# A change to a kernel

A Trainium2 kernel in raw Bass. Each change is traced through the code before it is run; then its result is given, and at the end why.

## The inputs

From the reference program:

~~~python
D_MODEL = 1024
BATCH = 1
SEQ = 512
DEPTH = 2
CHUNK = 64
RMS_EPS = 1e-6
S5_WIDTH = 512
S5_GROUP_CH = 16
S5_GROUPS = S5_WIDTH // S5_GROUP_CH
S5_STATE = 64
ML_HEADS = 4
ML_HEAD_DIM = 128
ML_WIDTH = ML_HEADS * ML_HEAD_DIM
ML_CONV = 4
AB_IN = S5_WIDTH + 3 * ML_WIDTH
AB_OUT = S5_WIDTH + ML_WIDTH
SWA_Q_HEADS = 16
SWA_KV_HEADS = 2
SWA_GROUP = SWA_Q_HEADS // SWA_KV_HEADS
SWA_HEAD_DIM = 64
SWA_WINDOW = 128
SWA_WIN_CHUNKS = SWA_WINDOW // CHUNK
SWA_QKV = (SWA_Q_HEADS + 2 * SWA_KV_HEADS) * SWA_HEAD_DIM
N_REL_BUCKETS = 32
REL_MAX_DIST = 128
D_FF = 2816
FFN_CONV = 3
N_EVEN = (DEPTH + 1) // 2
N_ODD = DEPTH // 2
kernel_name = 'hybrid_s5_mlstm_swa_convffn'
~~~

The reference program's inputs, by name, type and shape:

~~~text
x: float32 [1, 512, 1024]
rel_bias: float32 [32, 16]
norm_mix_g: float32 [2, 1024]
norm_ffn_g: float32 [2, 1024]
norm_final_g: float32 [1024]
ffn_w_up: float32 [2, 1024, 5632]
ffn_conv_w: float32 [2, 3, 2816]
ffn_conv_b: float32 [2, 2816]
ffn_w_down: float32 [2, 2816, 1024]
ab_w_in: float32 [1, 1024, 2048]
s5_log_dt: float32 [1, 32]
s5_a_re: float32 [1, 32, 64]
s5_a_im: float32 [1, 32, 64]
s5_b_re: float32 [1, 32, 64, 16]
s5_b_im: float32 [1, 32, 64, 16]
s5_c_re: float32 [1, 32, 16, 64]
s5_c_im: float32 [1, 32, 16, 64]
s5_d: float32 [1, 512]
s5_w_glu: float32 [1, 512, 512]
ml_conv_w: float32 [1, 4, 512]
ml_conv_b: float32 [1, 512]
ml_w_q: float32 [1, 4, 128, 128]
ml_w_k: float32 [1, 4, 128, 128]
ml_w_gates: float32 [1, 1536, 8]
ml_b_gates: float32 [1, 8]
ml_norm_g: float32 [1, 512]
ab_w_out: float32 [1, 1024, 1024]
swa_w_qkv: float32 [1, 1024, 1280]
swa_b_qkv: float32 [1, 1280]
swa_sinks: float32 [1, 16]
swa_w_o: float32 [1, 1024, 1024]
~~~

## The kernel

This version passes the check below. Parts that the changes do not touch are left out, as marked.

~~~python
from contextlib import ExitStack
import numpy as np
import concourse.bass as bass
from concourse import mybir
P = 128
SEQ = 512
DM = 1024
KB = DM // P
D_FF = 2816
FJ = D_FF // P
HEADS = 4
SB = SEQ // P
GROUPS, GCH, STATE = 32, 16, 64
PAIRS = GROUPS // 2
CH = P // GCH
NCH = SEQ // CH
SUP = 8
# ... lines 18 to 23 stand in the diff
T_DN = [T_UP[0] + 2 * FJ, T_UP[1] + 2 * FJ]
T_QKV = T_DN[0] + 3 * KB
NQKV = 11
T_WO = T_QKV + NQKV
T_END = T_DN[1] + 3 * KB
# ... lines 29 to 31 left out
O_DN = [O_UP[0] + 2 * FJ, O_UP[1] + 2 * FJ]
# ... lines 33 to 35 left out
RAWS, RING = 2, 4
COLS = {}
# ... lines 38 to 44 left out
NCOL = sum(w for _, w in COLS.values())
def used_count(t):
    return t + 1 if t < T_QK else t + 1 - 3
class Steps:
    def __init__(self, sem):
        self.sem, self.n, self.i, self.per = sem, 0, None, 0
    def up(self, ins):
        ins.then_inc(self.sem, 1)
        self.n += 1
    def value(self):
        return self.n if self.i is None else self.i * self.per + self.n
# ... lines 56 to 60 left out
def build(nc, wstream, xT, params, bc, consts, band, outT, u_scratch, y_scratch):
# ... lines 62 to 64 left out
    def sem(name):
        return ctx.enter_context(nc.semaphore(name))
    top = [nc.sbuf_base + (-nc.sbuf_base) % 64]
    def at(name, shape, offset, dt=f32):
        return nc.alloc_sbuf_tensor_at(name, shape, dt, offset=offset)
# ... lines 70 to 78 left out
    xn_at = top[0]
    xhi = sb("xhi", [P, KB, SEQ], f32r)
    xlo = sb("xlo", [P, KB, SEQ], f32r)
    con = sb("con", [P, 2, P])
    ident, tri = con[:, 0, :], con[:, 1, :]
    ones = sb("ones", [P, P])
    mean_w = sb("mean_w", [P, P])
    rstd = sb("rstd", [P, SEQ])
    sq = sb("sq", [P, 2, SEQ])
    ssum_at = top[0]
    ssum = sb("ssum", [P, SEQ])
    prm = sb("prm", [P, NCOL + 1])
    def col(name, j=0, parts=P):
        o = COLS[name][0] + j
        return prm[0:parts, o:o + 1]
    def cols(name, parts=P):
        o, n = COLS[name]
        return prm[0:parts, o:o + n]
    base = top[0]
    end = nc.sbuf_usable_end
    def plan(*items, start=base):
        o, out = start, []
        for name, shape, dt in items:
            out.append(at(name, shape, o, dt))
            o += size(shape)
        assert o <= end, (items[0][0], o - end)
        return out
# ... lines 106 to 111 left out
    F2 = [P, PAIRS, P]
    (fre, fim, gre, gim, m1re, m1im, uc, uperm, xchi, xclo, sigo, xs, ksb) = plan(
        ("fre", F2, f32), ("fim", F2, f32), ("gre", F2, f32), ("gim", F2, f32),
        ("m1re", F2, f32), ("m1im", F2, f32), ("uc", [P, GROUPS, NCH], f32), ("uperm", [P, 4, SEQ], f32),
        ("xchi", [P, 4, SEQ], f32r), ("xclo", [P, 4, SEQ], f32r), ("sigo", [P, 4, SEQ], f32),
        ("xs", [P, 2, PAIRS, NCH + 1], f32), ("ksb", [P, GCH, GROUPS], f32))
    o0 = base + 6 * size(F2) + 3 * 8192
    toep = at("toep", [P, CH, GCH, GROUPS], base + 2 * size(F2))
    xin = at("xin", [P, KB, SEQ], base + 4 * size(F2))
    qT = at("qT", [P, HEADS, SEQ], base + 4 * size(F2))
    kT = at("kT", [P, HEADS, SEQ], base + 5 * size(F2))
    vT = at("vT", [P, HEADS, SEQ], base + 6 * size(F2) + 8192)
    vtok = at("vtok", [P, HEADS, SB, P], base + 6 * size(F2) + 16384)
    yaf = at("yaf", [P, 4, SEQ], base + 6 * size(F2) + 16384)
# ... lines 126 to 134 stand in the diff
    s5x_at = tail + 4096 + 2112 + 4096 + 4096 + 2560
    q_re, q_im = plan(("q_re", [P, SUP, PAIRS], f32), ("q_im", [P, SUP, PAIRS], f32),
                      start=s5x_at)
# ... lines 138 to 145 stand in the diff
    arow = at("arow", [HEADS, SEQ], xn_at + 15 * 2048)
    nmrow = at("nmrow", [HEADS, 2, SEQ], ssum_at - 4096)
    (aq, akd, avT, vwin, bandsb, sbuf2, pbuf, ptb, obuf, st) = plan(
        ("aq", [P, 8, SEQ], f32), ("akd", [P, 2, WIN + SEQ], f32), ("avT", [P, WIN + SEQ], f32),
        ("vwin", [P, NC, P], f32), ("bandsb", [P, 8, P], f32), ("sbuf2", [P, 2, SEQ], f32),
        ("pbuf", [P, 2, SEQ], f32), ("ptb", [P, 2, SEQ], f32), ("obuf", [P, 8, SEQ], f32), ("st", [P, 2, 8, 4], f32))
    assert base + 16384 + 2 * 2304 + 2304 + 4096 + 4096 + 12288 + 16384 + 256 <= h_at
    outb = at("outb", [P, KB, SEQ], base)
    bank = [ctx.enter_context(nc.psum_tensor(f"bank{b}", [P, SEQ], f32)) for b in range(8)]
    raw_in = [sem(f"raw_in{s}") for s in range(RAWS)]
    hi_done, lo_done = sem("hi_done"), sem("lo_done")
    tile_used = sem("tile_used")
    out_freed = sem("out_freed")
    params_in, x_in, band_in = sem("params_in"), sem("x_in"), sem("band_in")
    consts_set = sem("consts_set")
    pads_set = sem("pads_set")
    sq_done, acc_done = sem("sq_done"), sem("acc_done")
    sum_clear = sem("sum_clear")
    mean_done, rstd_done, rms_done = sem("mean_done"), sem("rstd_done"), sem("rms_done")
    h_done = sem("h_done")
    xhi_done, xlo_done = sem("xhi_done"), sem("xlo_done")
    dve_step, act_step, pool_step = sem("dve_step"), sem("act_step"), sem("pool_step")
    conv_done, silu_done, a_done, ahi_done, alo_done = (sem(n) for n in (
        "conv_done", "silu_done", "a_done", "ahi_done", "alo_done"))
    u_saved, u_back = sem("u_saved"), sem("u_back")
    s5_recip, prep_done = sem("s5_recip"), sem("prep_done")
    ybhi_done, oahi_done, oalo_done = sem("ybhi_done"), sem("oahi_done"), sem("oalo_done")
    yahi_done = sem("yahi_done")
    mconv_done, xcf_done, xchi_done, xclo_done = (sem(n) for n in ("mconv_done", "xcf_done", "xchi_done", "xclo_done"))
    o_scaled, sigo_done = sem("o_scaled"), sem("sigo_done")
    dt_done, g_built, f_built, lam_sq = sem("dt_done"), sem("g_built"), sem("f_built"), sem("lam_sq")
    k_ready, k_copied, k_final, toep_clear, toep_built = (sem(n) for n in (
        "k_ready", "k_copied", "k_final", "toep_clear", "toep_built"))
    m1_ready, m1_copied = sem("m1_ready"), sem("m1_copied")
    s5in_ready, s5in_copied, scan_done = sem("s5in_ready"), sem("s5in_copied"), sem("scan_done")
    qk_ready, qk_copied, gates_ready, gates_copied, fsel_ready = (sem(n) for n in (
        "qk_ready", "qk_copied", "gates_ready", "gates_copied", "fsel_ready"))
    absf_done, expf_done, lnf_done, rows_done, sum_rows, emrow_done = (sem(n) for n in (
# ... lines 184 to 200 stand in the diff
    out_done, out_saved = sem("out_done"), sem("out_saved")
    block = ctx.enter_context(nc.Block())
    def wait_tile_used(eng, t):
        if isinstance(t, tuple):
            eng.wait_ge(tile_used, t[1] * t[2] + used_count(t[0]))
# ... lines 206 to 212 left out
    def _(sp):
        pairs_of = wstream.rearrange("(r s) p f -> r s p f", s=RAWS)
        sp.dma_start(con[:, :, :], consts).then_inc(params_in, 16)
        sp.dma_start(prm[:, 0:NCOL], params).then_inc(params_in, 16)
        for k in range(4):
            sp.dma_start(xin[:, 2 * k:2 * k + 2, :], xT[:, 2 * k:2 * k + 2, :]).then_inc(x_in, 16)
        sp.dma_start(bcp[:, :, :], bc).then_inc(params_in, 16)
        for t in range(RAWS):
            sp.dma_start(raw[:, t, :], wstream[t]).then_inc(raw_in[t], 16)
        def load(t, s, need):
            sp.wait_ge(lo_done, need)
            sp.dma_start(raw[:, s, :], wstream[t]).then_inc(raw_in[s], 16)
        def loads(t0, t1):
            with sp.Fori(t0 // 2, t1 // 2) as r:
                need0, need1 = sp.snap(r * 2 - 1), sp.snap(r * 2)
                sp.wait_ge(lo_done, need0)
                sp.dma_start(raw[:, 0, :], pairs_of[r, 0]).then_inc(raw_in[0], 16)
                sp.wait_ge(lo_done, need1)
                sp.dma_start(raw[:, 1, :], pairs_of[r, 1]).then_inc(raw_in[1], 16)
        loads(2, 10)
        sp.wait_ge(out_freed, 4)
        sp.dma_start(u_scratch.rearrange("m p s c -> p m (s c)"), uperm[:, :, :]).then_inc(u_saved, 16)
        sp.wait_ge(u_saved, 16)
        for s in range(CH):
            src = u_scratch.rearrange("m (g i) s c -> i (m g) s c", i=GCH)[:, :, CH - 1 - s, :]
            sp.dma_start(uc[s * GCH:(s + 1) * GCH, :, :], src).then_inc(u_back, 16)
        loads(10, T_QK)
        load(T_QK, 0, T_QK - 1)
        for t in range(T_QK + 1, T_OUT + 3):
            load(t, t % RAWS, t - 1)
        sp.wait_ge(k_final, 1)
        sp.wait_ge(toep_clear, 1)
        for t in range(CH):
# ... lines 246 to 260 stand in the diff
        load(T_OUT + 4, 1, T_OUT + 3)
        loads(T_OUT + 5, T_QKV + 3)
        sp.wait_ge(tile_used, used_count(T_DN[0] + 3 * KB - 1))
        sp.dma_start(bandsb[:, :, :], band).then_inc(band_in, 16)
        loads(T_QKV + 3, T_END)
        for m in range(KB):
            sp.wait_ge(out_done, m + 1)
            sp.dma_start(outT[:, m, :], outb[:, m, :]).then_inc(out_saved, 16)
        sp.wait_ge(out_saved, 16 * KB)
    @block.gpsimd
    def _(pool):
        steps = Steps(pool_step)
        G = nc.gpsimd
        def do(ins):
            steps.up(ins)
        def settle():
            pool.wait_ge(pool_step, steps.value())
        G.memset(ones[:, :], 1.0)
        G.memset(prm[:, NCOL:NCOL + 1], EPS)
        G.memset(mean_w[:, :], 1.0 / DM).then_inc(consts_set, 1)
        G.memset(xpad[:, 0:3], 0.0)
        G.memset(xs[:, :, :, 0:1], 0.0).then_inc(pads_set, 1)
        def sum_squares(first):
            for m in range(KB):
                add_square(KB * first + m, m)
# ... lines 286 to 298 stand in the diff
        T = S[12:16]
        li = cols("aim")
        def tt(o, a, b, op):
            do(G.tensor_tensor(o, a, b, op))
        def ts(o, a, s1, op0, s2=None, op1=ALU.bypass):
# ... lines 304 to 403 left out
        def axpy(dst, co, prev, a, b, shape):
            tt(a, co[0].to_broadcast(shape), prev[0], ALU.mult)
            half = [shape[0], PAIRS] + list(shape[2:])
# ... lines 407 to 433 left out
    def _(act):
        steps = Steps(act_step)
        A = nc.scalar.activation
# ... lines 437 to 441 left out
        def square(src, n, slot, i=0, per=0):
# ... lines 443 to 463 left out
        for t in range(16):
            split_hi(t + RING) if t + RING <= T_OUT else None
            if 4 <= t < 8:
# ... lines 467 to 470 left out
                A(xcf[:, :], cacc[:, :], ACT.Silu).then_inc(xcf_done, 1)
                act.wait_ge(xcf_done, m + 1)
                A(xchi[:, m, :], xcf[:, :], ACT.Copy).then_inc(xchi_done, 1)
            if t >= 12:
                m = t - 12
                act.wait_ge(out_freed, t + 1)
                A(sigo[:, m, :], sigo[:, m, :], ACT.Sigmoid).then_inc(sigo_done, 1)
        for b in range(8):
            act.wait_ge(m1_ready, b + 1)
            dst = (m1re if b < 4 else m1im)[:, 4 * (b % 4):4 * (b % 4) + 4, :]
            A(dst, bank[5 + b % 2][:, :].rearrange("p (j q) -> p j q", q=P), ACT.Copy).then_inc(m1_copied, 1)
        for r in range(2):
            act.wait_ge(s5in_ready, r + 1)
            for k in range(2):
                ins = A(xs[:, r, 8 * k:8 * k + 8, 1:NCH + 1],
                        bank[4 + 2 * r + k][:, :].rearrange("p (j c) -> p j c", c=NCH), ACT.Copy)
            ins.then_inc(s5in_copied, 1)
        split_hi(T_QK + RING)
        for hd in range(HEADS):
            act.wait_ge(vtok_ready, hd + 1)
            A(vtok[:, hd, :, :], bank[6 + hd % 2][:, :].rearrange("p (s v) -> p s v", v=P),
              ACT.Copy).then_inc(vtok_copied, 1)
        act.wait_ge(fsel_ready, 1)
        A(lf[:, :], bank[5][0:HEADS, :], ACT.Abs).then_inc(absf_done, 1)
        act.wait_ge(absf_done, 1)
        A(lf[:, :], lf[:, :], ACT.Exp, scale=-1.0).then_inc(expf_done, 1)
# ... lines 497 to 525 stand in the diff
            act.wait_ge(gelu_done, m + 1)
            A(xhi[:, m, :], uperm[:, m, :], ACT.Copy).then_inc(gahi_done, 1)
        for m in range(4):
            act.wait_ge(glu_ready, m + 1)
            A(gsig[:, m, :], bank[m][:, :], ACT.Sigmoid).then_inc(glusig_done, 1)
        split_hi(T_GLU + RING)
        split_hi(T_GLU + 1 + RING)
        for m in range(4):
            act.wait_ge(out_freed, O_GLU + m + 1)
            A(xhi[:, m, :], yaf[:, m, :], ACT.Copy).then_inc(yahi_done, 1)
# ... lines 536 to 540 left out
        def mlp(l):
            t0, d0 = T_UP[l], T_DN[l]
            with act.Fori(0, FJ // 2) as i:
                for jj in range(2):
# ... lines 545 to 547 left out
                    A(sbuf[:, :], cbuf[:, :], ACT.Silu).then_inc(silu_done, 1)
                    split_hi(t0 + 2 * jj + 1 + RING, i, 4)
                    act.wait_ge(a_done, i * 2 + (j + 1))
                    A(ahi[:, i * 2 + jj, :], abuf[:, :], ACT.Copy).then_inc(ahi_done, 1)
# ... lines 552 to 577 left out
        for w in range(2 * NC + 2):
# ... lines 579 to 590 left out
            if w >= 2:
# ... lines 592 to 594 left out
                A(obuf[:, 4 * kv:4 * kv + 4, WIN * c:WIN * (c + 1)],
                  bank[7][:, 0:4 * WIN].rearrange("p (j q) -> p j q", q=WIN), ACT.Copy).then_inc(ao_copied, 1)
        act.wait_ge(ao_copied, 2 * NC)
        for m in range(KB):
            A(xhi[:, m, :], obuf[:, m, :], ACT.Copy).then_inc(oahi_done, 1)
# ... lines 600 to 605 left out
    def _(dve):
        steps = Steps(dve_step)
        V = nc.vector
        def settle():
            dve.wait_ge(dve_step, steps.value())
        def split_lo(t, i=0, per=0):
            dve.wait_ge(hi_done, i * per + (t + 1))
            V.tensor_tensor(wlo[:, t % RING, :], raw[:, t % RAWS, :], whi[:, t % RING, :].bitcast(f32),
                            ALU.subtract).then_inc(lo_done, 1)
        def operand_lo(src, g, n, k):
            for m in range(KB):
                dve.wait_ge(xhi_done, KB * k + m + 1)
                V.scalar_tensor_tensor(out=xlo[:, m, :], in0=src[:, m, :], scalar=col(g, m),
                                       in1=xhi[:, m, :].bitcast(f32), op0=ALU.mult,
                                       op1=ALU.subtract).then_inc(xlo_done, 1)
            row_factor(n)
        def row_factor(n):
            dve.wait_ge(rms_done, n + 1)
            V.reciprocal(rstd[:, :], rstd[:, :]).then_inc(rstd_done, 1)
            dve.wait_ge(rstd_done, n + 1)
        dve.wait_ge(params_in, 48)
        dve.wait_ge(x_in, 64)
        for m in range(KB):
            dve.wait_ge(xhi_done, m + 1)
            V.scalar_tensor_tensor(out=xlo[:, m, :], in0=xin[:, m, :], scalar=col("g_mix0", m),
                                   in1=xhi[:, m, :].bitcast(f32), op0=ALU.mult,
# ... lines 632 to 637 stand in the diff
            wait_tile_used(dve, t)
            if t + RING <= T_OUT:
                split_lo(t + RING)
            src = bank[t % 4]
            m = t % 4
            if t < 4:
                V.tensor_tensor(uperm[:, m, :].rearrange("p (s c) -> p c s", s=CH),
                                src[:, :].rearrange("p (c s) -> p c s", s=CH),
                                rstd[:, :].rearrange("p (c s) -> p c s", s=CH), ALU.mult).then_inc(out_freed, 1)
            elif t < 8:
                V.tensor_tensor(xpad[:, 3:], src[:, :], rstd[:, :], ALU.mult).then_inc(out_freed, 1)
                dve.wait_ge(out_freed, t + 1)
                if m:
                    dve.wait_ge(xcf_done, m)
                steps.up(V.tensor_scalar(cacc[:, :], xpad[:, 3:], col("mlw", 4 * m + 3), col("mlb", m),
                                         ALU.mult, ALU.add))
                for w in (2, 1, 0):
                    settle()
                    ins = V.scalar_tensor_tensor(out=cacc[:, :], in0=xpad[:, w:w + SEQ],
                                                 scalar=col("mlw", 4 * m + w), in1=cacc[:, :],
                                                 op0=ALU.mult, op1=ALU.add)
                    if w:
                        steps.up(ins)
                ins.then_inc(mconv_done, 1)
                dve.wait_ge(xchi_done, m + 1)
                V.tensor_tensor(xclo[:, m, :], xcf[:, :], xchi[:, m, :].bitcast(f32),
                                ALU.subtract).then_inc(xclo_done, 1)
            elif t < 12:
                if m == 0:
                    dve.wait_ge(u_saved, 16)
                V.tensor_tensor(vT[:, m, :], src[:, :], rstd[:, :], ALU.mult).then_inc(out_freed, 1)
            else:
                V.tensor_tensor(sigo[:, m, :], src[:, :], rstd[:, :], ALU.mult).then_inc(out_freed, 1)
# ... lines 671 to 689 stand in the diff
        split_lo(T_QK + RING)
        dve.wait_ge(gates_ready, 1)
        V.tensor_scalar(g8[:, :], bank[4][0:8, :], col("bgate", 0, 8), None, ALU.add).then_inc(gates_copied, 1)
        dve.wait_ge(lnf_done, 1)
        steps.up(V.scalar_tensor_tensor(out=lf[:, :], in0=bank[5][0:HEADS, :], scalar=0.0, in1=lf[:, :],
                                        op0=ALU.min, op1=ALU.subtract))
        settle()
        steps.up(V.tensor_tensor_scan(fcum[:, :], ones[0:HEADS, 0:1].to_broadcast([HEADS, SEQ]), lf[:, :], 0.0,
                                      ALU.mult, ALU.add))
        settle()
        steps.up(V.tensor_tensor(arow[:, :], g8[0:HEADS, :], fcum[:, :], ALU.subtract))
        settle()
        steps.up(V.tensor_tensor_scan(lf[:, :], arow[:, :], arow[:, :], 0.0, ALU.max, ALU.max))
        settle()
        V.tensor_tensor(nmrow[:, 1, :], lf[:, :], fcum[:, :], ALU.add).then_inc(sum_rows, 1)
        V.tensor_scalar(nmrow[:, 0, :], lf[:, :], -1.0, None, ALU.mult).then_inc(rows_done, 1)
# ... lines 706 to 760 stand in the diff
                            ALU.subtract).then_inc(galo_done, 1)
        for m in range(4):
            dve.wait_ge(glusig_done, m + 1)
            V.tensor_tensor(yaf[:, m, :].rearrange("p (c s) -> p c s", s=CH),
                            uperm[:, m, :].rearrange("p (s c) -> p c s", s=CH),
                            gsig[:, m, :].rearrange("p (s c) -> p c s", s=CH), ALU.mult).then_inc(out_freed, 1)
        split_lo(T_GLU + RING)
        split_lo(T_GLU + 1 + RING)
        for m in range(4):
            dve.wait_ge(yahi_done, m + 1)
            V.tensor_tensor(xlo[:, m, :], yaf[:, m, :], xhi[:, m, :].bitcast(f32),
                            ALU.subtract).then_inc(ya_done, 1)
        def residual(t0, o0):
            for m in range(KB):
                wait_tile_used(dve, t0 + m)
                split_lo(t0 + m + RING)
                V.tensor_tensor(h[:, m, :], h[:, m, :], bank[(o0 + m) % 4][:, :], ALU.add).then_inc(out_freed, 1)
# ... lines 778 to 836 left out
        for m in range(NQKV):
            wait_tile_used(dve, T_QKV + m)
            split_lo(T_QKV + m + RING)
            dst = aq[:, m, :] if m < 8 else akd[:, m - 8, WIN:] if m < 10 else avT[:, WIN:]
# ... lines 841 to 881 left out
        for m in range(KB):
            dve.wait_ge(oahi_done, m + 1)
            V.tensor_tensor(xlo[:, m, :], obuf[:, m, :], xhi[:, m, :].bitcast(f32),
                            ALU.subtract).then_inc(oalo_done, 1)
# ... lines 886 to 893 left out
    def _(pe):
        MM = nc.tensor.matmul
        def block3(dst, slot, b, rhi, rlo, start, stop):
# ... lines 897 to 899 left out
            return MM(dst, wl, rhi, start=False, stop=stop)
        def product(t, o, i=0, per=0):
            pe.wait_ge(lo_done, i * per + (t + 1))
            if o >= 4:
                pe.wait_ge(out_freed, i * per + (o - 3))
            for b in range(KB):
                ins = block3(bank[o % 4][:, :], t % RING, b, xhi[:, b, :], xlo[:, b, :], b == 0, b == KB - 1)
            ins.then_inc(tile_used, 1)
        def mean(n):
            pe.wait_ge(acc_done, KB * (n + 1))
            MM(bank[7][:, :], mean_w[:, :], ssum[:, :], start=True, stop=True).then_inc(mean_done, 1)
        def transpose(dst, src, k):
            return nc.tensor.transpose(dst, src, ident[0:k, 0:k])
# ... lines 913 to 930 stand in the diff
            for k in range(4):
                ins = transpose(bank[5 + b % 2][:, k * P:(k + 1) * P],
# ... lines 933 to 943 stand in the diff
            ins.then_inc(s5in_ready, 1)
        pe.wait_ge(lo_done, T_QK + 1)
        pe.wait_ge(xclo_done, HEADS)
        for b in range(8):
# ... lines 948 to 951 left out
        for hd in range(HEADS):
            if hd >= 2:
                pe.wait_ge(vtok_copied, hd - 1)
            for s in range(SB):
                ins = transpose(bank[6 + hd % 2][:, s * P:(s + 1) * P], vT[:, hd, s * P:(s + 1) * P], P)
            ins.then_inc(vtok_ready, 1)
        pe.wait_ge(out_freed, O_QK + 8)
        for k in range(12):
            ins = MM(bank[4][0:8, :], cols("wg")[:, 8 * k:8 * k + 8], (qT, kT, vT)[k % 3][:, k // 3, :],
                     start=k == 0, stop=k == 11)
# ... lines 962 to 1019 stand in the diff
            pe.wait_ge(lo_done, t + 1)
            for b in range(4):
                ins = block3(bank[m][:, :], t % RING, 4 * (m % 2) + b, xhi[:, b, :], xlo[:, b, :], b == 0, b == 3)
            ins.then_inc(glu_ready, 1)
        pe.wait_ge(ya_done, 4)
        pe.wait_ge(yb_done, HEADS)
        for m in range(KB):
            product(T_OUT + m, O_OUT + m)
        def mlp(l):
            mean(1 + 2 * l)
# ... lines 1030 to 1033 left out
            with pe.Fori(0, 2) as i:
                for m in range(4):
                    pe.wait_ge(out_freed, i * 4 + (O_DN[l] + m - 3))
                    for part in range(3):
# ... lines 1038 to 1040 left out
                        for k in ks:
                            if k == 0 or k == FJ - 2:
                                pe.wait_ge(alo_done, FJ * (l + 1) - (2 if k == 0 else 0))
                            ins = block3(bank[(O_DN[l] + m) % 4][:, :], t % RING, k - ks[0], ahi[:, k, :],
                                         alo[:, k, :], k == 0, k == FJ - 1)
                        ins.then_inc(tile_used, 1)
# ... lines 1047 to 1052 left out
        for b in range(2):
            for k in range(4):
                c = 4 * b + k
                ins = transpose(bank[4 + b][:, k * P:(k + 1) * P], avT[:, c * WIN:c * WIN + P], P)
            ins.then_inc(vwin_ready, 1)
        pe.wait_ge(vwin_copied, 2)
        for w in range(2 * NC + 2):
            if w < 2 * NC:
# ... lines 1061 to 1063 left out
                for j in range(4):
                    for hf in range(2):
                        r = slice(AHD * hf, AHD * hf + AHD)
                        ins = MM(bank[4 + w % 2][r, j * P:(j + 1) * P],
# ... lines 1068 to 1070 left out
            if 1 <= w <= 2 * NC:
# ... lines 1072 to 1075 left out
                for j in range(4):
                    ins = transpose(bank[6][:, j * P:(j + 1) * P], pbuf[:, v % 2, j * P:(j + 1) * P], P)
                ins.then_inc(apt_ready, 1)
            if w >= 2:
# ... lines 1080 to 1085 left out
                for hf in range(2):
                    ins = MM(bank[7][AHD * hf:AHD * hf + AHD, 0:4 * WIN], vwin[:, c, AHD * kv:AHD * kv + AHD],
# ... lines 1088 to 1108 left out
def kernel(**inputs):
# ... lines 1110 to 1119 left out
    def mlp(l):
        up = _tiles(a["ffn_w_up"][l])
# ... lines 1122 to 1140 left out
    def pairs(v):
        v = v.reshape((PAIRS, P) + v.shape[2:])
        return np.moveaxis(v, 0, 1)
    prm = np.zeros((P, NCOL), f32)
# ... lines 1145 to 1165 left out
    put("aim", pairs(a["s5_a_im"][0]))
    put("wg", a["ml_w_gates"][0].reshape(12, P, 8).transpose(1, 0, 2).reshape(P, 96))
    bc = np.stack([pairs(a["s5_b_re"][0]), pairs(a["s5_b_im"][0]),
                   pairs(a["s5_c_re"][0].transpose(0, 2, 1)), pairs(a["s5_c_im"][0].transpose(0, 2, 1))], axis=1)
    bc = np.ascontiguousarray(bc.reshape(P, 4, PAIRS * GCH))
    consts = np.stack([np.eye(P, dtype=f32), np.triu(np.ones((P, P), f32))], axis=1)
    band = a["rel_bias"][_bucket()]
    band = band.transpose(2, 0, 1).reshape(QH // 2, 2 * WIN, 2 * WIN).transpose(1, 0, 2)
    xT = a["x"][0].T.reshape(KB, P, SEQ).transpose(1, 0, 2)
    nc = bacc.Bacc("TRN2", target_bir_lowering=False, num_devices=1)
    dt = mybir.dt.float32
    arrays = {"wstream": wstream, "xT": xT, "params": prm, "bc": bc, "consts": consts, "band": band}
    arrays = {k: np.ascontiguousarray(v) for k, v in arrays.items()}
# ... lines 1179 to 1185 stand in the diff
    return np.ascontiguousarray(out.transpose(2, 1, 0).reshape(1, SEQ, DM))
~~~

## The check

Each version is built for the chip and then run in the instruction-level simulator with its race detector on. The run must end, and the outputs must be finite and agree with the reference within bounds. A version can fail by a data race, a semaphore race, a deadlock, NaN or inf, wrong values, a read of memory that it has not written, or a refusal by the build. The simulator fills memory that was never written with NaN and refuses most reads of bytes that still belong to an earlier tile. The race detector takes semaphore waits and drains, with what follows from them, as order. Queue order serves between TensorE's matmuls and transposes, except in the row-tile case below; on another engine it does not order a compute instruction's write after an earlier compute instruction's read, whatever the distance. It also counts as data races, when nothing orders them, two engines on one PSUM bank and 32-partition quadrant, reads included; two matmuls from different row tiles of one tiling mode into one bank and quadrant; and two Pool instructions in which different Q7 cores both read or both write the same 16 partitions, the cores being counted from each operand's start partition. A wait on an engine's compute instruction covers its earlier compute instructions. Most reads of SBUF or PSUM bytes last written under another tensor's name are refused, padding included.

## Change 1, to the kernel above

~~~diff
--- before.py
+++ after.py
@@ -18,6 +18,9 @@
 QH, AHD, WIN = 16, 64, 64
 NC = SEQ // WIN
 EPS = 1e-6
+DEN_SCALE = EPS * P / DM
+NUM_BANK = (6, 0, 6, 6)
+Y_AFTER = ((), (), (0, 1), (2, 3))
 EXPM_LOG = 10
 T_IN, T_QK, T_GLU, T_OUT = 0, 16, 17, 19
 T_UP = [27, 114]
@@ -126,9 +129,8 @@
     ysb = at("ysb", [P, GROUPS, NCH], base + 6 * size(F2) + 24576)
     gsig = at("gsig", [P, 4, SEQ], base + 6 * size(F2) + 24576)
     tail = base + 6 * size(F2) + 6 * 8192 + size([P, 2, PAIRS, NCH + 1]) + 2048
-    nmb, emb, ebuf, wbuf, hb, h2 = plan(
-        ("nmb", [P, SEQ], f32), ("emb", [P, SEQ], f32), ("ebuf", [P, 2, SEQ], f32),
-        ("wbuf", [P, 2, SEQ], f32), ("hb", [P, SEQ], f32), ("h2", [P, SEQ], f32), start=tail)
+    ebuf, wbuf, hb = plan(
+        ("ebuf", [P, SB, SEQ], f32), ("wbuf", [P, 2, SEQ], f32), ("hb", [P, 2, SEQ], f32), start=tail)
     bcp, xpad, cacc, xcf, ptmp, sm = plan(
         ("bcp", [P, 4, PAIRS * GCH], f32), ("xpad", [P, 3 + SEQ], f32), ("cacc", [P, SEQ], f32),
         ("xcf", [P, SEQ], f32), ("ptmp", [P, 4, 256], f32), ("sm", [P, 40, PAIRS], f32), start=tail)
@@ -138,8 +140,10 @@
     keep_at = s5x_at + 1024
     acol, = plan(("acol", [P, SB, HEADS], f32), start=keep_at)
     qk2, aj2 = plan(("qk2", [P, 2 * PAIRS, SUP], f32), ("aj2", [P, 2 * PAIRS, SUP], f32), start=ssum_at)
-    st1 = at("st1", [P, 2 * PAIRS, 64], xn_at)
-    st2 = at("st2", [P, 2 * PAIRS, 64], xn_at + 4 * 4 * SEQ * 2)
+    st1 = at("st1", [P, 2 * PAIRS, SUP], xn_at)
+    st2 = at("st2", [P, 2 * PAIRS, SUP], xn_at + 8 * 2048)
+    hsq = at("hsq", [P, SEQ], xn_at + 2048)
+    dsq = at("dsq", [P, 2, SEQ], xn_at + 2 * 2048)
     g8 = at("g8", [8, SEQ], xn_at + 6 * 2048)
     lf = at("lf", [HEADS, SEQ], xn_at + 7 * 2048)
     fcum = at("fcum", [HEADS, SEQ], xn_at + 14 * 2048)
@@ -184,17 +188,15 @@
         "absf_done", "expf_done", "lnf_done", "rows_done", "sum_rows", "emrow_done"))
     acol_ready, acol_copied, vtok_ready, vtok_copied = (sem(n) for n in (
         "acol_ready", "acol_copied", "vtok_ready", "vtok_copied"))
-    nmb_ready, nmb_copied, emb_ready, emb_copied = (sem(n) for n in (
-        "nmb_ready", "nmb_copied", "emb_ready", "emb_copied"))
-    earg_done, e_done, sc_ready, w_done, w_used = (sem(n) for n in (
-        "earg_done", "e_done", "sc_ready", "w_done", "w_used"))
-    hh_done, hsq_done, hms_ready, hms_read, yb_done = (sem(n) for n in (
-        "hh_done", "hsq_done", "hms_ready", "hms_read", "yb_done"))
+    nmb_ready, emb_ready, e_done, sc_ready, w_done, w_used = (sem(n) for n in (
+        "nmb_ready", "emb_ready", "e_done", "sc_ready", "w_done", "w_used"))
+    hsq_done, dsq_done, num_gated, floor_done, hms_ready, hms_added, hfac_done, yb_done = (sem(n) for n in (
+        "hsq_done", "dsq_done", "num_gated", "floor_done", "hms_ready", "hms_added", "hfac_done", "yb_done"))
     y_ready, y_copied, y_saved, y_back, gelu_done = (sem(n) for n in (
         "y_ready", "y_copied", "y_saved", "y_back", "gelu_done"))
     gahi_done, galo_done, glu_ready, glusig_done, ya_done = (sem(n) for n in (
         "gahi_done", "galo_done", "glu_ready", "glusig_done", "ya_done"))
-    x_back, den_abs = sem("x_back"), sem("den_abs")
+    x_back = sem("x_back")
     qkv_done, vwin_ready, vwin_copied = sem("qkv_done"), sem("vwin_ready"), sem("vwin_copied")
     asc_ready, asc_done, aexp_done, anorm_done, apt_ready, apt_copied, ao_ready, ao_copied = (sem(n) for n in (
         "asc_ready", "asc_done", "aexp_done", "anorm_done", "apt_ready", "apt_copied", "ao_ready", "ao_copied"))
@@ -246,15 +248,15 @@
             sp.dma_start(toep[(CH - 1 - t) * GCH:P, t, :, :],
                          ksb[0:(t + 1) * GCH, :, :]).then_inc(toep_built, 16)
         load(T_OUT + 3, 0, T_OUT + 2)
-        sp.wait_ge(y_copied, 4)
-        sp.dma_start(y_scratch.rearrange("s i g c -> (s i) (g c)"),
-                     ysb[:, :, :].rearrange("p g c -> p (g c)")).then_inc(y_saved, 16)
-        sp.wait_ge(y_saved, 16)
-        for m in range(4):
-            for g in range(8):
-                src = y_scratch.rearrange("s i g c -> i g s c")[:, 8 * m + g, :, :]
-                dst = uperm[g * GCH:(g + 1) * GCH, m, :].rearrange("p (s c) -> p s c", s=CH)
-                sp.dma_start(dst, src).then_inc(y_back, 16)
+        for half in range(2):
+            sp.wait_ge(y_copied, 2 * half + 2)
+            for s in range(CH):
+                sp.dma_start(y_scratch.rearrange("g i s c -> s i g c")[s, :, 16 * half:16 * half + 16, :],
+                             ysb[s * GCH:(s + 1) * GCH, 16 * half:16 * half + 16, :]).then_inc(y_saved, 16)
+            sp.wait_ge(y_saved, 16 * CH * (half + 1))
+            for m in (2 * half, 2 * half + 1):
+                sp.dma_start(uperm[:, m, :], y_scratch.rearrange("(m g) i s c -> m (g i) (s c)", g=8)[m]
+                             ).then_inc(y_back, 16)
         sp.wait_ge(yb_done, HEADS)
         sp.wait_ge(galo_done, 4)
         sp.dma_start(h[:, :, :], xT).then_inc(x_back, 16)
@@ -286,13 +288,11 @@
         def add_square(n, m):
             pool.wait_ge(sq_done, n + 1)
             if m == 0:
-                if n:
-                    pool.wait_ge(mean_done, n // KB)
+                pool.wait_ge(mean_done, n // KB)
                 G.tensor_copy(ssum[:, :], sq[:, m % 2, :]).then_inc(acc_done, 1)
             else:
                 pool.wait_ge(acc_done, n)
                 G.tensor_tensor(ssum[:, :], ssum[:, :], sq[:, m % 2, :], ALU.add).then_inc(acc_done, 1)
-        sum_squares(0)
         pool.wait_ge(params_in, 48)
         S = [sm[:, j, :] for j in range(40)]
         lr, zr, zi, wr, wi, pr, pi, mr, mi, den, cr, ci = S[:12]
@@ -497,29 +497,50 @@
         act.wait_ge(expf_done, 1)
         A(lf[:, :], lf[:, :], ACT.Ln, bias=1.0).then_inc(lnf_done, 1)
         act.wait_ge(sum_rows, 1)
-        A(nmrow[:, 1, :], nmrow[:, 1, :], ACT.Exp, scale=-1.0).then_inc(emrow_done, 1)
-        for hd in range(HEADS):
+        A(nmrow[:, 1, :], nmrow[:, 1, :], ACT.Exp, scale=-2.0).then_inc(emrow_done, 1)
+        act.wait_ge(prep_done, 1)
+        act.wait_ge(k_final, 1)
+        def decay(hd, s):
             act.wait_ge(nmb_ready, hd + 1)
             if hd:
-                act.wait_ge(earg_done, SB * hd)
-            A(nmb[:, :], bank[7][:, :], ACT.Copy).then_inc(nmb_copied, 1)
-            for s in range(SB):
-                n = SEQ - P * s
-                act.wait_ge(earg_done, SB * hd + s + 1)
-                A(ebuf[:, s % 2, 0:n], ebuf[:, s % 2, 0:n], ACT.Exp).then_inc(e_done, 1)
+                act.wait_ge(w_done, SB * (hd - 1) + s + 1)
+            A(ebuf[:, s, P * s:], bank[2][:, P * s:], ACT.Exp, bias=acol[:, s, hd:hd + 1]).then_inc(e_done, 1)
+        def head_squares(hd):
             act.wait_ge(w_used, SB * (hd + 1))
-            A(h2[:, :], bank[7][:, :], ACT.Abs).then_inc(den_abs, 1)
-            act.wait_ge(hh_done, hd + 1)
-            A(h2[:, :], hb[:, :], ACT.Square).then_inc(hsq_done, 1)
-            act.wait_ge(hms_ready, hd + 1)
-            A(h2[:, :], bank[0][:, :], ACT.Sqrt, bias=prm[:, NCOL:NCOL + 1], scale=float(DM // P)).then_inc(hms_read, 1)
+            if hd:
+                act.wait_ge(hms_ready, hd)
+            A(hsq[:, :], bank[NUM_BANK[hd]][:, :], ACT.Square).then_inc(hsq_done, 1)
+            if hd >= 2:
+                act.wait_ge(yb_done, hd - 1)
+            A(dsq[:, hd % 2, :], bank[NUM_BANK[hd] + 1][:, :], ACT.Square, scale=DEN_SCALE ** 0.5).then_inc(dsq_done, 1)
+        def head_factor(hd):
+            act.wait_ge(hms_added, hd + 1)
+            steps.up(A(dsq[:, hd % 2, :], dsq[:, hd % 2, :], ACT.Ln, scale=float(DM // P)))
+            act.wait_ge(act_step, steps.value())
+            A(dsq[:, hd % 2, :], dsq[:, hd % 2, :], ACT.Exp, scale=-0.5).then_inc(hfac_done, 1)
+        def head_hi(hd):
             act.wait_ge(o_scaled, hd + 1)
-            A(xhi[:, 4 + hd, :], hb[:, :], ACT.Copy).then_inc(ybhi_done, 1)
-        for n, q in enumerate((1, 2, 3, 0)):
-            act.wait_ge(y_ready, n + 1)
+            A(xhi[:, 4 + hd, :], hb[:, hd % 2, :], ACT.Copy).then_inc(ybhi_done, 1)
+        def s5_output(q):
+            act.wait_ge(y_ready, q + 1)
             A(ysb[:, 16 * (q // 2) + q % 2:16 * (q // 2) + 16:2, :],
-              bank[q][:, :].rearrange("p (g c) -> p g c", c=NCH), ACT.Copy).then_inc(y_copied, 1)
-        act.wait_ge(y_back, 16 * 32)
+              bank[q % 2][:, :].rearrange("p (g c) -> p g c", c=NCH), ACT.Copy).then_inc(y_copied, 1)
+        act.wait_ge(acol_copied, 1)
+        for s in range(SB):
+            decay(0, s)
+        for hd in range(HEADS):
+            if hd + 1 < HEADS:
+                decay(hd + 1, 0)
+                decay(hd + 1, 1)
+            head_squares(hd)
+            for q in Y_AFTER[hd]:
+                s5_output(q)
+            if hd + 1 < HEADS:
+                decay(hd + 1, 2)
+                decay(hd + 1, 3)
+            head_factor(hd)
+            head_hi(hd)
+        act.wait_ge(y_back, 16 * 4)
         for m in range(4):
             A(uperm[:, m, :], uperm[:, m, :], ACT.Gelu_apprx_tanh).then_inc(gelu_done, 1)
         for m in range(4):
@@ -632,6 +653,13 @@
                                    op1=ALU.subtract).then_inc(xlo_done, 1)
         for t in range(RING):
             split_lo(t)
+        for m in range(KB):
+            dve.wait_ge(sq_done, m + 1)
+            if m:
+                dve.wait_ge(acc_done, m)
+                V.tensor_tensor(ssum[:, :], ssum[:, :], sq[:, m % 2, :], ALU.add).then_inc(acc_done, 1)
+            else:
+                V.tensor_copy(ssum[:, :], sq[:, 0, :]).then_inc(acc_done, 1)
         row_factor(0)
         dve.wait_ge(pads_set, 1)
         for t in range(16):
@@ -671,19 +699,6 @@
             if t == 5:
                 dve.wait_ge(lam_sq, 1)
                 V.reciprocal(sm[:, 9, :], sm[:, 9, :]).then_inc(s5_recip, 1)
-        dve.wait_ge(k_ready, 1)
-        by_pair = ksb[:, :, :].rearrange("p i (j f) -> p f i j", f=2)
-        for f in range(2):
-            V.tensor_copy(by_pair[:, f], bank[(4, 7)[f]][:, 0:PAIRS * GCH].rearrange("p (j i) -> p i j", i=GCH)
-                          ).then_inc(k_copied, 1)
-        skip = cacc[0:GCH, :].rearrange("p (i g) -> p i g", i=GCH)
-        steps.up(V.tensor_tensor(skip, ident[0:GCH, 0:GCH].unsqueeze(2).to_broadcast([GCH, GCH, GROUPS]),
-                                 cols("ddiag", GCH).unsqueeze(1).to_broadcast([GCH, GCH, GROUPS]), ALU.mult))
-        dve.wait_ge(k_copied, 2)
-        settle()
-        V.tensor_tensor(ksb[0:GCH, :, :], ksb[0:GCH, :, :], skip, ALU.add).then_inc(k_final, 1)
-        dve.wait_ge(m1_ready, 8)
-        V.memset(toep[:, :, :, :], 0.0).then_inc(toep_clear, 1)
         for b in range(8):
             dve.wait_ge(qk_ready, b + 1)
             V.tensor_copy((qT if b < 4 else kT)[:, b % 4, :], bank[b % 4][:, :]).then_inc(out_freed, 1)
@@ -706,55 +721,72 @@
         dve.wait_ge(acol_ready, 1)
         V.tensor_copy(acol[:, :, :], bank[4][:, 0:SB * HEADS].rearrange("p (s h) -> p s h", h=HEADS)
                       ).then_inc(acol_copied, 1)
-        dve.wait_ge(prep_done, 1)
-        dve.wait_ge(acol_copied, 1)
+        dve.wait_ge(k_ready, 1)
+        by_pair = ksb[:, :, :].rearrange("p i (j f) -> p f i j", f=2)
+        for f in range(2):
+            V.tensor_copy(by_pair[:, f], bank[(6, 7)[f]][:, 0:PAIRS * GCH].rearrange("p (j i) -> p i j", i=GCH)
+                          ).then_inc(k_copied, 1)
+        dve.wait_ge(xcf_done, HEADS)
+        skip = cacc[0:GCH, :].rearrange("p (i g) -> p i g", i=GCH)
+        steps.up(V.tensor_tensor(skip, ident[0:GCH, 0:GCH].unsqueeze(2).to_broadcast([GCH, GCH, GROUPS]),
+                                 cols("ddiag", GCH).unsqueeze(1).to_broadcast([GCH, GCH, GROUPS]), ALU.mult))
+        dve.wait_ge(k_copied, 2)
+        settle()
+        V.tensor_tensor(ksb[0:GCH, :, :], ksb[0:GCH, :, :], skip, ALU.add).then_inc(k_final, 1)
+        def weights(k):
+            hd, s = k // SB, k % SB
+            dve.wait_ge(e_done, k + 1)
+            diag = ebuf[:, s, P * s:P * (s + 1)]
+            steps.up(V.scalar_tensor_tensor(out=diag, in0=diag, scalar=1.0, in1=tri, op0=ALU.min, op1=ALU.mult))
+            settle()
+            dve.wait_ge(sc_ready, k + 1)
+            if k >= 2:
+                dve.wait_ge(w_used, k - 1)
+            V.scalar_tensor_tensor(out=wbuf[:, k % 2, 0:SEQ - P * s], in0=bank[4 + k % 2][:, 0:SEQ - P * s],
+                                   scalar=float(P) ** -0.5, in1=ebuf[:, s, P * s:],
+                                   op0=ALU.mult, op1=ALU.mult).then_inc(w_done, 1)
+        def head_gate(hd):
+            dve.wait_ge(hsq_done, hd + 1)
+            V.tensor_tensor(hb[:, hd % 2, :], bank[NUM_BANK[hd]][:, :], sigo[:, hd, :], ALU.mult).then_inc(num_gated, 1)
+            dve.wait_ge(emb_ready, hd + 1)
+            dve.wait_ge(dsq_done, hd + 1)
+            V.scalar_tensor_tensor(out=dsq[:, hd % 2, :], in0=bank[3][:, :], scalar=DEN_SCALE,
+                                   in1=dsq[:, hd % 2, :], op0=ALU.mult, op1=ALU.max).then_inc(floor_done, 1)
+        def head_sum(hd):
+            dve.wait_ge(hms_ready, hd + 1)
+            dve.wait_ge(floor_done, hd + 1)
+            V.tensor_tensor(dsq[:, hd % 2, :], dsq[:, hd % 2, :], bank[3][:, :], ALU.add).then_inc(hms_added, 1)
+        def head_scale(hd):
+            dve.wait_ge(num_gated, hd + 1)
+            dve.wait_ge(hfac_done, hd + 1)
+            V.tensor_tensor(hb[:, hd % 2, :], hb[:, hd % 2, :], dsq[:, hd % 2, :], ALU.mult).then_inc(o_scaled, 1)
+        def head_lo(hd):
+            dve.wait_ge(ybhi_done, hd + 1)
+            V.tensor_tensor(xlo[:, 4 + hd, :], hb[:, hd % 2, :], xhi[:, 4 + hd, :].bitcast(f32),
+                            ALU.subtract).then_inc(yb_done, 1)
+        for m in range(HEADS):
+            dve.wait_ge(sigo_done, m + 1)
+            steps.up(V.tensor_scalar(sigo[:, m, :], sigo[:, m, :], col("mlg", m), None, ALU.mult))
+        settle()
+        weights(0)
         for hd in range(HEADS):
-            dve.wait_ge(emb_ready, hd + 1)
-            V.tensor_copy(emb[:, :], bank[6][:, :]).then_inc(emb_copied, 1)
-            dve.wait_ge(nmb_copied, hd + 1)
-            def exp_argument(s):
-                n = SEQ - P * s
-                if s >= 2 or hd:
-                    dve.wait_ge(w_done, SB * hd + s - 1)
-                V.tensor_scalar(ebuf[:, s % 2, 0:n], nmb[:, P * s:], acol[:, s, hd:hd + 1], 0.0,
-                                ALU.add, ALU.min).then_inc(earg_done, 1)
-            exp_argument(0)
-            exp_argument(1)
-            for s in range(SB):
-                k = SB * hd + s
-                n = SEQ - P * s
-                dve.wait_ge(sc_ready, k + 1)
-                dve.wait_ge(e_done, k + 1)
-                if k >= 2:
-                    dve.wait_ge(w_used, k - 1)
-                steps.up(V.scalar_tensor_tensor(out=wbuf[:, k % 2, 0:n], in0=bank[4 + k % 2][:, 0:n],
-                                                scalar=float(P) ** -0.5, in1=ebuf[:, s % 2, 0:n],
-                                                op0=ALU.mult, op1=ALU.mult))
-                settle()
-                V.tensor_tensor(wbuf[:, k % 2, 0:P], wbuf[:, k % 2, 0:P], tri, ALU.mult).then_inc(w_done, 1)
-                if s + 2 < SB:
-                    exp_argument(s + 2)
-            dve.wait_ge(w_used, SB * (hd + 1))
-            dve.wait_ge(emb_copied, hd + 1)
-            dve.wait_ge(den_abs, hd + 1)
-            steps.up(V.tensor_tensor(h2[:, :], h2[:, :], emb[:, :], ALU.max))
-            settle()
-            steps.up(V.reciprocal(h2[:, :], h2[:, :]))
-            settle()
-            V.tensor_tensor(hb[:, :], bank[6][:, :], h2[:, :], ALU.mult).then_inc(hh_done, 1)
-            dve.wait_ge(hms_ready, hd + 1)
-            dve.wait_ge(hms_read, hd + 1)
-            steps.up(V.reciprocal(h2[:, :], h2[:, :]))
-            settle()
-            dve.wait_ge(hh_done, hd + 1)
-            steps.up(V.tensor_tensor(hb[:, :], hb[:, :], h2[:, :], ALU.mult))
-            settle()
-            dve.wait_ge(sigo_done, HEADS)
-            V.scalar_tensor_tensor(out=hb[:, :], in0=hb[:, :], scalar=col("mlg", hd), in1=sigo[:, hd, :],
-                                   op0=ALU.mult, op1=ALU.mult).then_inc(o_scaled, 1)
-            dve.wait_ge(ybhi_done, hd + 1)
-            V.tensor_tensor(xlo[:, 4 + hd, :], hb[:, :], xhi[:, 4 + hd, :].bitcast(f32),
-                            ALU.subtract).then_inc(yb_done, 1)
+            weights(SB * hd + 1)
+            if hd == 0:
+                V.memset(toep[:, :, :, :], 0.0).then_inc(toep_clear, 1)
+            weights(SB * hd + 2)
+            if hd:
+                head_sum(hd - 1)
+            weights(SB * hd + 3)
+            if hd:
+                head_scale(hd - 1)
+            if hd + 1 < HEADS:
+                weights(SB * (hd + 1))
+            if hd:
+                head_lo(hd - 1)
+            head_gate(hd)
+        head_sum(HEADS - 1)
+        head_scale(HEADS - 1)
+        head_lo(HEADS - 1)
         for m in range(4):
             dve.wait_ge(gahi_done, m + 1)
             V.tensor_tensor(xlo[:, m, :], uperm[:, m, :], xhi[:, m, :].bitcast(f32),
@@ -913,18 +945,11 @@
         pe.wait_ge(params_in, 48)
         pe.wait_ge(consts_set, 1)
         pe.wait_ge(xlo_done, KB)
-        product(0, 0)
-        mean(0)
-        for t in range(1, 16):
+        for t in range(16):
             product(t, t)
+            if t == 2:
+                mean(0)
         pe.wait_ge(g_built, 1)
-        for g in range(GROUPS):
-            r = slice(STATE * (g % 2), STATE * (g % 2) + STATE)
-            j = g // 2
-            dst = bank[(4, 7)[g % 2]][:, j * GCH:(j + 1) * GCH]
-            MM(dst, gre[r, j, :], bcp[r, 2, j * GCH:(j + 1) * GCH], start=True, stop=False)
-            ins = MM(dst, gim[r, j, :], bcp[r, 3, j * GCH:(j + 1) * GCH], start=False, stop=True)
-        ins.then_inc(k_ready, 1)
         for b in range(8):
             if b >= 2:
                 pe.wait_ge(m1_copied, b - 1)
@@ -933,11 +958,10 @@
                                 (gre if b < 4 else gim)[:, 4 * (b % 4) + k, :], P)
             ins.then_inc(m1_ready, 1)
         pe.wait_ge(m1_copied, 8)
-        pe.wait_ge(k_copied, 2)
         pe.wait_ge(u_back, 16 * CH)
         pe.wait_ge(rstd_done, 1)
         for r, m1 in enumerate((m1re, m1im)):
-            for g in range(GROUPS):
+            for g in list(range(0, GROUPS, 2)) + list(range(1, GROUPS, 2)):
                 p0, j = STATE * (g % 2), g // 2
                 ins = MM(bank[4 + 2 * r + j // 8][p0:p0 + STATE, (j % 8) * NCH:(j % 8 + 1) * NCH],
                          m1[:, j, p0:p0 + STATE], uc[:, g, :], start=True, stop=True)
@@ -962,58 +986,78 @@
         ins.then_inc(gates_ready, 1)
         pe.wait_ge(gates_copied, 1)
         MM(bank[5][0:HEADS, :], ident[0:8, HEADS:8], g8[:, :], start=True, stop=True).then_inc(fsel_ready, 1)
+        pe.wait_ge(vtok_copied, HEADS)
+        for f in range(2):
+            r = slice(STATE * f, STATE * f + STATE)
+            for j in range(PAIRS):
+                dst = bank[(6, 7)[f]][:, j * GCH:(j + 1) * GCH]
+                MM(dst, gre[r, j, :], bcp[r, 2, j * GCH:(j + 1) * GCH], start=True, stop=False)
+                ins = MM(dst, gim[r, j, :], bcp[r, 3, j * GCH:(j + 1) * GCH], start=False, stop=True)
+        ins.then_inc(k_ready, 1)
         pe.wait_ge(rows_done, 1)
         for s in range(SB):
             ins = transpose(bank[4][:, s * HEADS:(s + 1) * HEADS], arow[:, s * P:(s + 1) * P], HEADS)
         ins.then_inc(acol_ready, 1)
-        pe.wait_ge(vtok_copied, HEADS)
-        pe.wait_ge(emrow_done, 1)
-        pe.wait_ge(acol_copied, 1)
+        def broadcast_row(hd, row):
+            pick = ident[0:HEADS, hd:hd + 1].to_broadcast([HEADS, P])
+            if row == 0:
+                pe.wait_ge(e_done, SB * hd) if hd else None
+            else:
+                pe.wait_ge(hms_added, hd) if hd else None
+            MM(bank[2 + row][:, :], pick, nmrow[:, row, :], start=True, stop=True).then_inc(
+                (nmb_ready, emb_ready)[row], 1)
         def head_scores(k):
             hd, s = k // SB, k % SB
             if k >= 2:
                 pe.wait_ge(w_done, k - 1)
             MM(bank[4 + k % 2][:, 0:SEQ - P * s], kT[:, hd, s * P:(s + 1) * P], qT[:, hd, s * P:],
                start=True, stop=True).then_inc(sc_ready, 1)
+        def mean_square(hd):
+            pe.wait_ge(hsq_done, hd + 1)
+            pe.wait_ge(floor_done, hd + 1)
+            MM(bank[3][:, :], mean_w[:, :], hsq[:, :], start=True, stop=True).then_inc(hms_ready, 1)
+        def s5_output(q):
+            pe.wait_ge(toep_built, 16 * CH)
+            if q >= 2:
+                pe.wait_ge(y_copied, q - 1)
+            pairs = range(8 * (q // 2), 8 * (q // 2) + 8)
+            r = slice(STATE * (q % 2), STATE * (q % 2) + STATE)
+            dst = {j: bank[q % 2][:, (j % 8) * NCH:(j % 8 + 1) * NCH] for j in pairs}
+            for j in pairs:
+                g = 2 * j + q % 2
+                MM(dst[j], toep[:, :, :, g].rearrange("p s i -> p (s i)"), uc[:, g, :], start=j == pairs[0], stop=False)
+            pe.wait_ge(scan_done, 1)
+            for j in pairs:
+                MM(dst[j], fre[r, j, :], xs[r, 0, j, 0:NCH], start=False, stop=False)
+                ins = MM(dst[j], fim[r, j, :], xs[r, 1, j, 0:NCH], start=False, stop=j == pairs[-1])
+            ins.then_inc(y_ready, 1)
+        broadcast_row(0, 0)
+        pe.wait_ge(k_copied, 2)
+        head_scores(0)
+        head_scores(1)
+        pe.wait_ge(emrow_done, 1)
         for hd in range(HEADS):
-            if hd:
-                pe.wait_ge(hh_done, hd)
-            pick = ident[0:HEADS, hd:hd + 1].to_broadcast([HEADS, P])
-            MM(bank[7][:, :], pick, nmrow[:, 0, :], start=True, stop=True).then_inc(nmb_ready, 1)
-            MM(bank[6][:, :], pick, nmrow[:, 1, :], start=True, stop=True).then_inc(emb_ready, 1)
-            if hd:
-                pe.wait_ge(hsq_done, hd)
-                if hd >= 2:
-                    pe.wait_ge(hms_read, hd - 1)
-                MM(bank[0][:, :], mean_w[:, :], h2[:, :], start=True, stop=True).then_inc(hms_ready, 1)
-            head_scores(SB * hd)
             for s in range(SB):
                 k = SB * hd + s
-                if s + 1 < SB:
-                    head_scores(k + 1)
+                before = (0, 0, 1, 3)[hd]
+                if s == 0 and before:
+                    pe.wait_ge(num_gated, before)
+                    pe.wait_ge(dsq_done, before)
                 pe.wait_ge(w_done, k + 1)
-                if s == 0:
-                    pe.wait_ge(nmb_copied, hd + 1)
-                    pe.wait_ge(emb_copied, hd + 1)
                 w = wbuf[:, k % 2, 0:SEQ - P * s]
-                MM(bank[6][:, P * s:], vtok[:, hd, s, :], w, start=s == 0, stop=s == SB - 1)
-                MM(bank[7][:, P * s:], ones[:, :], w, start=s == 0, stop=s == SB - 1).then_inc(w_used, 1)
-        pe.wait_ge(hsq_done, HEADS)
-        pe.wait_ge(hms_read, HEADS - 1)
-        MM(bank[0][:, :], mean_w[:, :], h2[:, :], start=True, stop=True).then_inc(hms_ready, 1)
-        pe.wait_ge(toep_built, 16 * CH)
-        pe.wait_ge(scan_done, 1)
-        for q in (1, 2, 3, 0):
-            if q == 0:
-                pe.wait_ge(hms_read, HEADS)
-            for j in range(8 * (q // 2), 8 * (q // 2) + 8):
-                g = 2 * j + q % 2
-                r = slice(STATE * (g % 2), STATE * (g % 2) + STATE)
-                dst = bank[q][:, (j % 8) * NCH:(j % 8 + 1) * NCH]
-                MM(dst, toep[:, :, :, g].rearrange("p s i -> p (s i)"), uc[:, g, :], start=True, stop=False)
-                MM(dst, fre[r, j, :], xs[r, 0, j, 0:NCH], start=False, stop=False)
-                ins = MM(dst, fim[r, j, :], xs[r, 1, j, 0:NCH], start=False, stop=True)
-            ins.then_inc(y_ready, 1)
+                MM(bank[NUM_BANK[hd]][:, P * s:], vtok[:, hd, s, :], w, start=s == 0, stop=s == SB - 1)
+                MM(bank[NUM_BANK[hd] + 1][:, P * s:], ones[:, :], w, start=s == 0, stop=s == SB - 1).then_inc(w_used, 1)
+                if k + 2 < SB * HEADS:
+                    head_scores(k + 2)
+                if s == 0 and hd:
+                    mean_square(hd - 1)
+                if s == 2:
+                    if hd + 1 < HEADS:
+                        broadcast_row(hd + 1, 0)
+                    broadcast_row(hd, 1)
+            for q in Y_AFTER[hd]:
+                s5_output(q)
+        mean_square(HEADS - 1)
         pe.wait_ge(galo_done, 4)
         for m in range(4):
             t = T_GLU + m // 2
@@ -1179,7 +1223,7 @@
     aps = {k: nc.dram_tensor(k, v.shape, dt, kind="ExternalInput").ap() for k, v in arrays.items()}
     outT = nc.dram_tensor("outT", (P, KB, SEQ), dt, kind="ExternalOutput").ap()
     u_scratch = nc.dram_tensor("u_scratch", (4, P, CH, NCH), dt, kind="Internal").ap()
-    y_scratch = nc.dram_tensor("y_scratch", (CH, GCH, GROUPS, NCH), dt, kind="Internal").ap()
+    y_scratch = nc.dram_tensor("y_scratch", (GROUPS, GCH, CH, NCH), dt, kind="Internal").ap()
     build(nc, **aps, outT=outT, u_scratch=u_scratch, y_scratch=y_scratch)
     r = run_bass_kernel_spmd(nc, [arrays], core_ids=[0])
     out = r.results[0]["outT"]
~~~

### Trace

**1. Hunks in order.**
- Constants `DEN_SCALE`, `NUM_BANK = (6, 0, 6, 6)`, `Y_AFTER`.
- Tail plan: `ebuf` grows to `[P, 4, 512]`, `hb` gets two slots, `nmb`, `emb`, `h2` go.
- `st1`, `st2` shrink; `hsq` at `xn_at+2048`, `dsq` at `xn_at+4096`.
- Semaphores renamed; `den_abs` goes.
- SP: the y round trip in two halves (`y_copied`, `y_saved`, `y_back`).
- Pool: `sum_squares(0)` removed.
- ACT: `decay` reads bank 2; `head_squares`, `head_factor`, `head_hi`, `s5_output` interleaved.
- DVE: the first square sum is added; the `ksb` block moves later and reads banks 6, 7; the `toep` memset moves into head 0; new head functions.
- PE: `mean(0)` after `product(2)`; K matmuls move to banks 6, 7; the S5 input is reordered; new head loop on banks 0 to 7.
- `y_scratch` reshaped.

**2. Space.** The old plan took 2048+2048+4096+4096+2048+2048 = 16384 bytes. The new one takes 8192+4096+4096 = 16384. `s5x_at` is tail+16960, so `q_re` and `acol` stay clear. `st1` covers xn+0..1024, `hsq` 2048..4096, `dsq` 4096..8192, `g8` starts at 12288, `st2` covers 16384..17408. No overlap.

**3. Tail aliases.** `bcp` is tail+0..4096, under `ebuf[:, 0:2]`. The K matmuls read `bcp` later than before. Can `decay(0,0)` overwrite it early? ACT has `act.wait_ge(k_final, 1)`, which follows `k_copied` 2 and `k_ready`. The same wait covers `skip` in `cacc` (tail+6208..8256, overlapping `ebuf` slot 3 and `wbuf` slot 0). DVE's `weights(0)` waits `e_done` 1, which follows `k_final` and `prep_done`. `hb` over `ptmp` and `sm` is written later still. Each first read of `ebuf[:, s, P*s:]` follows a write under that name.

**4. Square sum.** DVE waits `sq_done m+1` and `acc_done m`, giving `acc_done` 8; `mean(0)` waits 8. `product(0..2)` need `lo_done` 3 at most, and `split_lo` over `range(RING)` precedes the sum on DVE. No cycle shows; the ACT lines for `square` are left out.

**5. Banks 6, 7 for K.** PE waits `vtok_copied` 4, after ACT's `xs` copies. The two row tiles write different banks. The first head matmul into bank 6 follows `pe.wait_ge(k_copied, 2)`. Closed.

**6. The removed `pe.wait_ge(acol_copied, 1)`.** `head_scores(0)` writes bank 4, which DVE reads for `acol`. DVE issues the `acol` copy before the `k_copied` copies, and a wait on an engine's compute instruction covers its earlier compute instructions, so `k_copied` 2 orders it. It also covers DVE's bank 5 read and, through `lnf_done`, ACT's.

**7. `toep` memset.** It overlays `gre`, `gim`, whose last PE readers are now the K matmuls. DVE waited `k_ready` 1 earlier. The old `m1_ready` 8 wait is covered by it. ACT's possible `gre` accesses precede `e_done`; Pool's precede `prep_done`. SP waits `k_final` and `toep_clear`.

**8. Bank 2.** `broadcast_row(1,0)` at hd 0, s 2 waits `e_done` 4: all four reads of head 0. For head 3 it waits 12. `decay(hd,s)` waits `nmb_ready hd+1` and `w_done 4(hd-1)+s+1`, the last reader of `ebuf` slot s. Closed.

**9. Bank 3.** Sequence per head: `broadcast_row(hd,1)` (waits `hms_added hd`), DVE floor read (`emb_ready`), `mean_square` (`floor_done hd+1`), `head_sum` (`hms_ready`). Each write follows the previous read.

**10. Numerator banks.** Head 0 uses 6, 7. ACT reads 6, then 7; DVE reads 6 after `hsq_done`, so no shared bank. Head 1 uses 0, 1, freed by `out_freed O_QK+8`. Head 2 waits `num_gated` 1, `dsq_done` 1; head 3 waits 3 and 3, reachable: `head_gate(2)` follows `weights(12)`, which needs `head_scores(12)` issued at k = 10 and `decay(3,0)` before `head_squares(2)`.

**11. S5 output on banks 0, 1.** `s5_output(0)` runs after head 2. Were head 1's reads done? PE ran `mean_square(1)` at hd 2, s 0, waiting `floor_done` 2, which covers `num_gated` 2 on DVE and `dsq_done` 2. q = 2, 3 wait `y_copied` 1, 2. Accumulation: only `j == pairs[0]` has `start`. The Trainium skill, PSUM page, says that this clears the bank's bits, and that later matmuls on disjoint columns overwrite where clear and add where set. All outputs span 128 partitions, so the sums are right. Row groups 0:64 and 64:128 go to different banks. Within one bank, the 128-row `toep` matmuls and 64-row ones are different tiling modes.

**12. `hb` slots.** `head_gate(2)` writes slot 0 waiting only on `hsq_done` 3. Are `head_lo(0)` and `head_hi(0)` ordered before it? `head_lo(0)` is followed on DVE by `weights(6)`, whose `settle()` waits on a later DVE instruction and so covers it; `head_lo(0)` itself waited `ybhi_done` 1. Same for slot 1 and `head_gate(3)`. `hsq` rewrite waits `hms_ready hd`; `dsq` rewrite waits `yb_done hd-1`.

**13. Deadlock.** ACT trip 0 ends in `head_factor(0)` (`hms_added` 1) and `head_hi(0)` (`o_scaled` 1). DVE order at hd 1: `weights(5)`, `weights(6)`, `head_sum(0)`, `weights(7)`, `head_scale(0)`. These need `e_done` 8, given by `decay(1,2)`, `decay(1,3)` before `head_factor(0)`; those wait `w_done` 3, 4. `mean_square(0)` at k = 4 needs `floor_done` 1, from `head_gate(0)` before `weights(5)`. `weights(8)` needs `decay(2,0)`: `nmb_ready` 3 at k = 6, `w_done` 5. Trip 2: ACT's `s5_output(0)` waits for PE past k = 11; `weights(11)` needs `e_done` 12, from trip 1. PE's `toep_built` needs SP past the loads to `T_OUT+2` = 21, `lo_done` 21; DVE has split to `T_QK+RING` = 20, giving 21. No cycle.

**14. `hsq`, `dsq` over `xhi[:, 1:4]`.** Written after the input products. `gahi` rewrites `xhi[:, 0:4]` after `y_back` 64 and `gelu_done`. Is PE's `mean_square(3)` read of `hsq` earlier? ACT's `head_factor(3)` waited `hms_added` 4, and `head_hi(3)` waited `o_scaled` 4. Pool's scan lines using `st1`, `st2` are left out; the `SUP` shape rests on them.

**15. y DMAs.** `y_saved` is waited at full totals 128 and 256, and half 1 is issued after the wait at 128. `y_back` is waited only at 64. Half 0 holds g 0..15, m 0, 1; `(g i)` and `(s c)` merge contiguously. Half 0's reload reads g 0..15 while half 1 writes 16..31: disjoint.

**16. Values.** The unclamped `Exp` can exceed 1 below the diagonal. `min` with 1.0 then `tri` removes it; an inf needs a stabiliser rise above 88 within 128 positions, unlikely. Normalisation: 8·(Σnum²/1024 + EPS/8·den²) = mean num² + EPS·den², and its power −0.5 equals the old factor. `Exp` scale −2 gives the squared floor. The argument is positive.

**17. Forecast.** No printed line gives an unordered access, a cycle or a stale read. The riskiest new access is `s5_output(0)` and `(1)` writing banks 0, 1 after head 1, closed by `pe.wait_ge(floor_done, hd + 1)` in `mean_square(1)`. Remaining risk lies in the unseen Pool and ACT lines. A pass is forecast.

Verdict before the run: it passes the check (chance of passing: 62 in 100).

### Result

The version passed the check.

## Why change 1 passed

A near version failed with a data race:

~~~text
PsumBankConflict: PSUM bank conflict (core 0): Activation READ(bank6) and the earlier DVE READ(bank6) both use PSUM bank 6, partitions 0-31, and nothing orders them: the earlier instruction is DVE instruction #111 and engine Activation is only synchronized with DVE instructions through #108.
Prior Instruction I-2191 : DVE TensorTensor wait:S[w_used]>=4 out=[dt.float32@hb_93_set:[[1024, 128], [1, 512]]] in=[dt.float32@bank6_set:[[512, 128], [1, 512]], dt.float32@sigo_79_set:[[2048, 128], [1, 512]]] op=AluOpType.mult  update:S[num_gated]++1
[cut]
~~~

From that version to this one:

~~~diff
--- before.py
+++ after.py
@@ -747,5 +747,5 @@
                                    op0=ALU.mult, op1=ALU.mult).then_inc(w_done, 1)
         def head_gate(hd):
-            dve.wait_ge(w_used, SB * (hd + 1))
+            dve.wait_ge(hsq_done, hd + 1)
             V.tensor_tensor(hb[:, hd % 2, :], bank[NUM_BANK[hd]][:, :], sigo[:, hd, :], ALU.mult).then_inc(num_gated, 1)
             dve.wait_ge(emb_ready, hd + 1)
@@ -1026,9 +1026,9 @@
             for j in pairs:
                 g = 2 * j + q % 2
-                MM(dst[j], toep[:, :, :, g].rearrange("p s i -> p (s i)"), uc[:, g, :], start=True, stop=False)
+                MM(dst[j], toep[:, :, :, g].rearrange("p s i -> p (s i)"), uc[:, g, :], start=j == pairs[0], stop=False)
             pe.wait_ge(scan_done, 1)
             for j in pairs:
                 MM(dst[j], fre[r, j, :], xs[r, 0, j, 0:NCH], start=False, stop=False)
-                ins = MM(dst[j], fim[r, j, :], xs[r, 1, j, 0:NCH], start=False, stop=True)
+                ins = MM(dst[j], fim[r, j, :], xs[r, 1, j, 0:NCH], start=False, stop=j == pairs[-1])
             ins.then_inc(y_ready, 1)
         broadcast_row(0, 0)
~~~

The weakest place is the numerator bank of each head, `bank[NUM_BANK[hd]]`, which two engines read: ACT in `head_squares` (`A(hsq[:, :], bank[NUM_BANK[hd]][:, :], ACT.Square).then_inc(hsq_done, 1)`) and DVE in `head_gate` (the multiply by `sigo` into `hb`).

The rule comes from the check and from the Trainium skill, "PSUM — Partial Sum Buffer": two engines on one bank and quadrant collide even when both only read, and colliding readers mostly get wrong data.

The line that keeps it right is `dve.wait_ge(hsq_done, hd + 1)`. ACT waits `w_used` at `SB * (hd + 1)`, squares the bank and raises `hsq_done`. DVE's read therefore follows both the matmuls and ACT's read. ACT's next read goes to `NUM_BANK[hd] + 1`, a different bank.

The near version had `dve.wait_ge(w_used, SB * (hd + 1))` there. Both engines were released by the same count, 4 for head 0, with no order between them. The message shows this: I-2191 waits `S[w_used]>=4`, reads `bank6` and `sigo`, writes `hb` and raises `num_gated`. The ACT read is cut from the message; it is likely the `hsq` Square of head 0, since `NUM_BANK[0]` is 6. The kernel before the change had ACT read bank 7 and DVE read bank 6 at this point. No chip run is shown. The second hunk of that diff is another matter, which the message does not report: with `start=True` on each `toep` matmul, each one clears the bits of the whole bank, so the later `fre` matmuls of earlier pairs would overwrite instead of add.

The trace in hindsight. Step 10 decided it: "DVE reads 6 after `hsq_done`, so no shared bank", the exact line the near version lacked. Step 11 checked another line that differs, `start=j == pairs[0]`. Two steps hold a false detail, though their conclusions stand. Step 12 says that `head_lo(0)` is followed by `weights(6)`; it runs after `weights(8)`, so the `settle()` that covers it is the one in `weights(9)`. Step 13 says that the loads to `T_OUT+2` need `lo_done` 21; `load(t, t % RAWS, t - 1)` waits for 20 at t = 21.

Some steps rested on left-out lines or a guess:
- Step 4 relied on ACT's `square`.
- Step 7 relied on the unseen ACT and Pool accesses to `gre`.
- Step 13 took `RING` = 4, from `RAWS, RING = 2, 4`, and relied on ACT's first `split_hi` calls, which are left out, for DVE's printed splits to reach `lo_done` 21.
- Step 14 relied on Pool's scan over `st1` and `st2`.
- Step 16 guessed that the unclamped `Exp` stays finite.

The pass settles these for the simulator and these inputs only. Step 17 ranked `s5_output` on banks 0, 1 as riskiest; the near run points to bank 6.

To carry over. When a change gives one matmul result in PSUM a second reader on another engine, check that one reader is ordered after the other, as by a wait on the other's completion semaphore or on a later compute instruction of its engine. Both waiting on the matmul's semaphore leaves two reads of one bank and quadrant unordered.
